# One hybrid gated-recurrence layer with adaptive modulation for prompt and sample tokens

A Trainium2 kernel in Tile, and a series of changes to it. Each change is traced through the code, then its result is given.

The kernel walks the prompt in blocks of 512 tokens, the last block also carrying 64 sample tokens. Each block runs a modulated norm, the HGRN heads (`hg_proj`, `hg_chunks`), a gated recurrence (`rg_in`, `rg_scan`, `rg_out`), an output projection and an eight-group feed-forward part. Large matmuls use a high and a low float32r part of each operand, split on `S` and on `G` or `V`, and accumulate in the PSUM tags `mu`, `md` and `ax`. Their weights stream through `raw` and `w` tiles by DMAs from `Q`. Tracked data dependencies, slot releases, the explicit `gate` edges and `issue_after` order the work, while `sec` ranks choose among the work that is ready.

## The kernel

This version passes the check below.

~~~python
from contextlib import ExitStack, contextmanager
import numpy as np
import concourse.bass as bass
import concourse.tile as tile
from concourse import mybir
from concourse._compat import with_exitstack
F32 = mybir.dt.float32
F32R = mybir.dt.float32r
I32 = mybir.dt.int32
U8 = mybir.dt.uint8
AF = mybir.ActivationFunctionType
ALU = mybir.AluOpType
AX = mybir.AxisListType
PSUM = bass.MemoryType.PSUM
DRAM = bass.MemoryType.DRAM
P = 128
D = 1024
KD = 8
DFF = 4096
NH = 4
BLK = 512
LS = 64
EPS = 1e-6
ADA = [11, 13, 15]
AFIN = [16, 18, 20]
PARTS = [0, 1, 2, 4, 3, 5]
SH1, SC1, G1, SC2, SH2, G2 = range(6)
CFG = dict(hd=2, w=6, raw=3, gr="G",adak=(), proj="GV",proj0="GV", vo="GV", up="VG", down="VV")
KID = [0, 1, 2, 4, 5, 6, 7, 3]
RANK = dict(o0=17, o1=17.1, o2=17.2, o3=17.3, os=17.4, iv=10, p0=12, rgi=14, rgs=14.5, p1=16, og=18, p2=20, p3=22, gr=24, c0=5, c1=6, c2=7, c3=8, cs=9, O=60)
GELU_C = 1.0 / 0.044715
GELU_K = 2.0 * 0.7978845608028654 * 0.044715
def consts():
    ident = np.eye(P, dtype=np.float32)
    masks = np.zeros((P, 7, 64), np.float32)
    s = np.arange(P)[:, None]
    j = np.arange(64)[None, :]
    for l in range(7):
        hs = 1 << l
        masks[:, l] = s // hs == 2 * (j // hs)
    return ident, masks
IN_UNIT = [c for c in range(24)]
def layout(inputs):
    a = {k: np.ascontiguousarray(v) for k, v in inputs.items()}
    d = {k: a[k] for k in ("x_prompt", "x_sample", "state_hgrn", "rg_wa", "rg_wx", "final_gain")}
    names = ("c_prompt", "c_sample", "b_ada", "conv_w", "conv_b", "rg_ba", "rg_bx", "rg_lambda",
             "hg_lb_logits", "hg_norm_gain", "cache_conv", "state_rglru")
    a["b_ada"] = a["b_ada"].reshape(6, D)[PARTS]
    rows = np.concatenate([a[k].reshape(-1, P) for k in names])
    small = np.zeros((P, P), np.float32)
    small[:, :len(rows)] = rows.T
    d["small"] = small
    def cols(w, n):
        return w.reshape(KD, P, -1, n).transpose(2, 1, 0, 3)
    win = a["w_in"][0]
    units = []
    for c in range(0, 24):
        if 8 <= c < 16:
            if c % 2 == 0:
                u = cols(win[:, c * P:(c + 2) * P], 256)[0]
                units += [u[:, 0:4].reshape(P, 1024), u[:, 4:8].reshape(P, 1024)]
        else:
            units.append(cols(win[:, c * P:(c + 1) * P], P)[0].reshape(P, 1024))
    d["w_in"] = np.stack(units)
    d["w_up"] = np.ascontiguousarray(cols(a["w_up"][0], P)).reshape(DFF // P, P, 1024)
    d["w_out"] = np.ascontiguousarray(
        a["w_out"][0].reshape(4, 2, P, 2, 512).transpose(3, 0, 2, 1, 4)).reshape(8, P, 1024)
    d["w_down"] = np.ascontiguousarray(
        a["w_down"][0].reshape(8, 2, 2, P, 2, 512).transpose(0, 4, 1, 3, 2, 5)).reshape(32, P, 1024)
    wa = a["w_ada"][0].reshape(KD, P, 6, KD, P)
    d["w_ada1"] = np.ascontiguousarray(wa[:, :, 0:2].transpose(3, 1, 0, 2, 4)).reshape(KD, P, KD, 2 * P)
    d["w_ada2"] = np.ascontiguousarray(wa[:, :, PARTS[2:]].transpose(2, 0, 1, 3, 4)).reshape(4, KD, P, D)
    d["ident"], d["masks"] = consts()
    return d
@with_exitstack
def hymba_step(ctx: ExitStack, tc: tile.TileContext, i: dict, o: dict):
    nc = tc.nc
    V, S, G, T, Q = nc.vector, nc.scalar, nc.gpsimd, nc.tensor, nc.sync
    SEQ = i["x_prompt"].shape[1]
    NB = SEQ // BLK
    xp = i["x_prompt"][0]
    xs = i["x_sample"][0]
    w_ada1, w_ada2, w_in, w_out = i["w_ada1"], i["w_ada2"], i["w_in"], i["w_out"]
    w_up, w_down = i["w_up"], i["w_down"]
    EG = dict(G=G, V=V)[CFG["gr"]]
    EP = [dict(G=G, V=V)[x] for x in CFG["proj"]]
    EP0 = [dict(G=G, V=V)[x] for x in CFG["proj0"]]
    EU = [dict(G=G, V=V)[x] for x in CFG["up"]]
    EV = [dict(G=G, V=V)[x] for x in CFG["vo"]]
    ED = [dict(G=G, V=V)[x] for x in CFG["down"]]
    def pool(name, bufs, **k):
        return ctx.enter_context(tc.tile_pool(name=name, bufs=bufs, **k))
    cst = pool("cst", 1)
    xtp = pool("xtp", 1)
    mgp = pool("mgp", 2)
    wp = pool("wp", CFG["w"])
    rawp = pool("rawp", CFG["raw"])
    vop = pool("vop", 5)
    hdp = pool("hdp", CFG["hd"])
    xap = pool("xap", 2)
    rowp = pool("rowp", 2)
    smp = pool("smp", 7)
    adp = pool("adp", 1)
    pmu = pool("pmu", 3, space=PSUM)
    pmd = pool("pmd", 2, space=PSUM)
    pax = pool("pax", 3, space=PSUM)
    dr = pool("dr", 1, space=DRAM)
    x2d = dr.tile([SEQ + LS, D], F32, name="x2d")
    gscr = dr.tile([4, D], F32, name="gscr")
    if CFG.get("show"):
        print("SBUF left", nc.sbuf_bytes_remaining)
    with tc.high_priority(offset=tc.cur_priority + 1000):
        cols = cst.tile([P, P], F32, name="cols")
        Q.dma_start(cols, i["small"])
        ident = cst.tile([P, P], F32, name="ident")
        Q.dma_start(ident, i["ident"])
        ones = cst.tile([P, 1], F32, name="ones")
        G.memset(ones, 1.0)
        silc = cst.tile([P, 2, KD], F32, name="silc")
        sg = cst.tile([P, 2 * KD], F32, name="silc_sg")
        S.activation(sg, cols[:, 0:16], AF.Sigmoid)
        V.tensor_mul(silc.rearrange("p a k -> p (a k)"), cols[:, 0:16], sg)
        V.tensor_scalar(cols[:, 24:32], cols[:, 24:32], 1.0, None, op0=ALU.add)
        V.tensor_scalar(cols[:, 40:48], cols[:, 40:48], 1.0, None, op0=ALU.add)
    masks = cst.tile([P, 7, 64], U8, name="masks")
    rgw = cst.tile([P, 4, 2, P], F32, name="rgw")
    Sst_s = cst.tile([P, NH, P], F32, name="Sst_s")
    lbt = cst.tile([P, 6, 4], F32, name="lbt")
    lb, omlb, momlb = lbt[:, 0], lbt[:, 1], lbt[:, 2]
    spt = cst.tile([P, 6, 4], F32, name="spt")
    sp8, msp8 = spt[:, 0], spt[:, 1]
    def gate_consts():
        mx, e0, e1 = lbt[:, 3], lbt[:, 4], lbt[:, 5]
        V.tensor_max(mx, cols[:, 96:100], cols[:, 100:104])
        V.tensor_sub(e0, cols[:, 96:100], mx)
        V.tensor_sub(e1, cols[:, 100:104], mx)
        S.activation(lbt[:, 4:6], lbt[:, 4:6], AF.Exp)
        V.tensor_add(mx, e0, e1)
        V.reciprocal(mx, mx)
        V.tensor_mul(lb, e0, mx)
        V.tensor_scalar(omlb, lb, -1.0, 1.0, op0=ALU.mult, op1=ALU.add)
        V.tensor_scalar(momlb, lb, -1.0, None, op0=ALU.add)
        z, w, w2, acc = (spt[:, n] for n in range(2, 6))
        lam = cols[:, 92:96]
        V.tensor_scalar(w, lam, -1.0, None, op0=ALU.mult)
        V.tensor_tensor(z, lam, w, op=ALU.min)
        S.activation(z, z, AF.Exp)
        V.tensor_scalar_max(sp8, w, 0.0)
        V.tensor_scalar(w, z, 2.0, None, op0=ALU.add)
        V.reciprocal(w, w)
        V.tensor_mul(w, w, z)
        V.tensor_mul(w2, w, w)
        V.tensor_scalar(acc, w2, 2.0 / 17.0, 2.0 / 15.0, op0=ALU.mult, op1=ALU.add)
        for n in (13, 11, 9, 7, 5, 3, 1):
            V.tensor_mul(acc, acc, w2)
            V.tensor_scalar(acc, acc, 2.0 / n, None, op0=ALU.add)
        V.tensor_mul(acc, acc, w)
        V.tensor_add(sp8, sp8, acc)
        V.tensor_scalar(sp8, sp8, 8.0, None, op0=ALU.mult)
        V.tensor_scalar(msp8, sp8, -1.0, None, op0=ALU.mult)
    def load_small():
        mraw = xap.tile([P, 7, 64], F32, tag="xa", name="mraw")
        Q.dma_start(mraw, i["masks"])
        G.tensor_copy(masks, mraw)
        G.memset(rgw, 0.0)
        for m, nm in enumerate(("rg_wa", "rg_wx")):
            for hf in range(2):
                Q.dma_start(
                    rgw[hf * 64:hf * 64 + 64, :, m, hf * 64:hf * 64 + 64],
                    i[nm][0].rearrange("(c h) a b -> h a c b", h=2)[hf],
                )
        Q.dma_start(Sst_s, i["state_hgrn"][0, 0].rearrange("h d v -> d h v"))
    Sst = cst.tile([P, NH, P], F32, name="Sst")
    carry = cst.tile([P, 4, 3], F32, name="carry")
    hcol = cst.tile([P, 4], F32, name="hcol")
    hcol_s = cst.tile([P, 4], F32, name="hcol_s")
    carry_s = cst.tile([P, 4, 3], F32, name="carry_s")
    modc = cst.tile([P, 6, 2, KD], F32, name="modc")
    def split_raw(raw, eng):
        wt = wp.tile([P, 2, 1024], F32R, tag="w", name="wt")
        S.copy(wt[:, 0], raw)
        eng.tensor_tensor(wt[:, 1], raw, wt[:, 0].bitcast(F32), op=ALU.subtract)
        return wt
    def load_raw(src, pool_=None, tag="raw", after=None):
        raw = (pool_ or rawp).tile([P, 1024], F32, tag=tag, name="raw")
        d = Q.dma_start(raw, src)
        if after is not None:
            gate(d, after)
        return raw
    def unit(wmat, u, nco, eng):
        return split_raw(load_raw(wmat[u]), eng).rearrange("p a (k c) -> p a k c", c=nco)
    acc0 = []
    HL = ((0, 0), (0, 1), (1, 0))
    def ada_sum(acc, raw, which, k0, n):
        for k in range(n):
            ck = silc[:, which, k0 + k:k0 + k + 1]
            if k0 + k < 2:
                V.tensor_scalar(acc[:, k % 2], raw[:, k], ck, None, op0=ALU.mult)
            else:
                V.scalar_tensor_tensor(acc[:, k % 2], raw[:, k], ck, acc[:, k % 2], op0=ALU.mult, op1=ALU.add)
    def ada_fin(acc, which, j):
        V.tensor_add(acc[:, 0], acc[:, 0], acc[:, 1])
        ps = pax.tile([P, 512], F32, tag="ax", name="ps_ada")
        for m in range(2):
            mm = T.matmul(ps[:, m:m + 1], lhsT=acc[:, 0, m * P:(m + 1) * P], rhs=ones, start=True, stop=True)
        V.tensor_add(modc[:, 0:2, which, j], ps[:, 0:2], cols[:, 16 + j:32 + j:8])
        return mm
    def ada_first(which):
        accs = adp.tile([P, 2, 2, 2 * P], F32, tag="ada", name="ada_acc")
        for j in range(KD):
            acc = accs[:, j % 2]
            for k0 in (0, 4):
                raw = load_raw(w_ada1[j][:, k0:k0 + 4].rearrange("p k c -> p (k c)"), vop, "vo", *acc0)
                ada_sum(acc, raw.rearrange("p (k c) -> p k c", k=4), which, k0, 4)
                if k0 == 0 and j:
                    ada_fin(accs[:, 1 - j % 2], which, j - 1)
                yield
        ada_fin(acc, which, KD - 1)
    def ada_part(part, which, after=None):
        acc = (rowp if after else adp).tile([P, D], F32, tag="row" if after else "ada", name="ada_acc")
        for k in range(KD):
            src = w_ada2[part - 2, k]
            if after:
                raw = load_raw(src, *((vop, "vo") if k % 2 else (adp, "ada")), after[0])
            else:
                raw = load_raw(src, vop, "vo", *acc0)
            ck = silc[:, which, k:k + 1]
            if k == 0:
                V.tensor_scalar(acc, raw, ck, None, op0=ALU.mult)
            elif after and k in CFG["adak"]:
                S.mul(raw, raw, ck)
                G.tensor_add(acc, acc, raw)
            else:
                V.scalar_tensor_tensor(acc, raw, ck, acc, op0=ALU.mult, op1=ALU.add)
            yield
        ps = pax.tile([P, 512], F32, tag="ax", name="ps_ada")
        for k in range(KD):
            T.matmul(ps[:, k:k + 1], lhsT=acc[:, k * P:(k + 1) * P], rhs=ones, start=True, stop=True)
        mc = modc[:, part, which]
        V.tensor_add(mc, ps[:, 0:KD], cols[:, 16 + part * 8:24 + part * 8])
        if part in (G1, G2):
            ps = pax.tile([P, 512], F32, tag="ax", name="ps_row")
            T.transpose(ps[:KD, :P], mc, ident)
            gr = smp.tile([KD, P], F32, tag="grow", name="grow", bufs=1)
            V.tensor_copy(gr, ps[:KD, :P])
            r = (part == G2) * 2 + which
            Q.dma_start(gscr[r].rearrange("(k p) -> k p", p=P), gr)
    def row_load(src, n=P, after=None):
        t = rowp.tile([P, 1028], F32, tag="row", name="row")
        t = t[:, :D]
        d = Q.dma_start(t[:n], src.partition_broadcast(n))
        if after is not None:
            gate(d, after)
        return t
    def rsqrt(ms, n, nn):
        y = smp.tile([P, 8], F32, tag="rsq", name="rsq")
        t = smp.tile([P, 8], F32, tag="rst", name="rst")
        p = smp.tile([P, 8], F32, tag="rsp", name="rsp")
        yi = y.bitcast(I32)
        V.tensor_scalar(yi[:n, :nn], ms[:n, :nn].bitcast(I32), -0.5, float(0x5F3759DF), op0=ALU.mult, op1=ALU.add)
        y, t, p = y[:n, :nn], t[:n, :nn], p[:n, :nn]
        if nn == 1:
            V.scalar_tensor_tensor(t, y, ms[:n, :1], y, op0=ALU.mult, op1=ALU.mult)
        else:
            V.tensor_mul(t, y, y)
            V.tensor_mul(t, t, ms[:n, :nn])
        V.tensor_scalar(t, t, -1.0, 1.0, op0=ALU.mult, op1=ALU.add)
        V.tensor_scalar(p, t, 63.0 / 256.0, None, op0=ALU.mult)
        for cf in (35.0 / 128.0, 5.0 / 16.0, 3.0 / 8.0, 0.5):
            V.scalar_tensor_tensor(p, p, cf, t, op0=ALU.add, op1=ALU.mult)
        V.scalar_tensor_tensor(y, p, 1.0, y, op0=ALU.add, op1=ALU.mult)
        return y
    def rms_rstd(x, junk, n):
        ss = smp.tile([P, 8], F32, tag="ss", name="ss")
        S.activation(junk[:n], x[:n], AF.Square, accum_out=ss[:n, 0:1])
        V.tensor_scalar(ss[:n, 0:1], ss[:n, 0:1], 1.0 / D, EPS, op0=ALU.mult, op1=ALU.add)
        return rsqrt(ss, n, 1)
    def norm_T(xn, hn, XT, t0, n, which, psc, psh):
        hv = hn.rearrange("p (k t) -> p k t", t=P)
        for hf in range(2):
            ps = pax.tile([P, 512], F32, tag="ax", name="ps_T")
            for q in range(4):
                k = hf * 4 + q
                T.transpose(ps[:, q * P:q * P + n], xn[:n, k * P:(k + 1) * P], ident[:n, :n])
            for q in range(4):
                k = hf * 4 + q
                sc, sh = modc[:, psc, which, k:k + 1], modc[:, psh, which, k:k + 1]
                if q % 2:
                    V.tensor_scalar(hv[:, k, :n], ps[:, q * P:q * P + n], sc, sh, op0=ALU.mult, op1=ALU.add)
                else:
                    S.activation(hv[:, k, :n], ps[:, q * P:q * P + n], AF.Identity, scale=sc, bias=sh)
            ks = slice(hf * 4, hf * 4 + 4)
            S.copy(XT.p[0][:, ks, t0:t0 + n], hv[:, ks, :n])
            V.tensor_tensor(XT.p[1][:, ks, t0:t0 + n], hv[:, ks, :n], XT.p[0][:, ks, t0:t0 + n].bitcast(F32), op=ALU.subtract)
            if which:
                XT.pair(ks)
    class Split:
        def __init__(self, pool, tag, k, name):
            t = pool.tile([P, k, 1216], F32R, tag=tag, name=name)
            self.p, self.s = (t[:, :, 0:576], t[:, :, 640:1216]), t[:, :, 512:640]
        def pair(self, ks):
            G.tensor_copy(self.s[:, ks, LS:], self.p[1][:, ks, BLK:BLK + LS].bitcast(F32))
    class Block:
        pass
    blocks = []
    for b in range(NB):
        B = Block()
        B.b, B.last = b, b == NB - 1
        B.ready, B.late = {}, None
        B.T = BLK + (LS if B.last else 0)
        B.pieces = [(0, 288), (288, 288)] if B.last else [(0, 512)]
        B.toks = [(t * P, P, 0, xp, b * BLK + t * P) for t in range(4)]
        if B.last:
            B.toks = B.toks + [(BLK, LS, 1, xs, 0)]
        B.order = [4, 0, 1, 2, 3] if B.last else [0, 1, 2, 3]
        B.segs = [(0, BLK, 0)] + ([(BLK, LS, 1)] if B.last else [])
        blocks.append(B)
    def rows(tok):
        return P if tok[2] else tok[1]
    def passes(tok, x, k):
        t0, n, which = tok[:3]
        if which:
            return [(x.s[:, k], 0), (x.s[:, k], 1)]
        return [(x.p[q][:, k, t0:t0 + n], a) for a, q in HL]
    def halves(dst, ps, n, which):
        if not which:
            return ps[:n]
        S.copy(dst, ps[n:2 * n])
        V.tensor_tensor(dst, dst, ps[:n], op=ALU.add)
        return dst
    def cuts(B):
        for p0, pn in B.pieces:
            for s0, sn, which in B.segs:
                a, e = max(p0, s0), min(p0 + pn, s0 + sn)
                if a < e:
                    yield (p0, pn), which, a, e
    def gate(dma, ins):
        tc.add_manual_dep(dma.ins, ins.ins.name,
                          mybir.DependencyInfo(mybir.DependencyClass.Sync, mybir.DependencyReason.DATA),
                          reason="late load")
    def phase_A(B, after=None):
        B.XT = Split(xtp, "xt", KD, "XT1")
        for t0, n, which, src, r0 in B.toks:
            x = xap.tile([P, D], F32, tag="xa", name="x_a")
            d = Q.dma_start(x[:n], src[r0:r0 + n])
            if after is not None:
                gate(d, after)
            hd = hdp.tile([P, 2560], F32, tag="hd", name="hd_a")
            rs = rms_rstd(x, hd[:, :D], n)
            V.tensor_scalar(x[:n], x[:n], rs[:n, 0:1], None, op0=ALU.mult)
            norm_T(x, hd[:, 0:D], B.XT, t0, n, which, SC1, SH1)
    def phase_A0(B):
        raw = mgp.tile([P, KD, BLK], F32, tag="mg", name="xT0")
        B.XT = Split(xtp, "xt", KD, "XT1")
        aw = mgp.tile([P, 2, KD, 2 * P], F32, tag="mg", name="ada_w")
        ring = [hdp.tile([P, 2560], F32, tag="hd", name="ada_h")[:, :2048].rearrange("p (k c) -> p k c", k=KD)
                for _ in range(2)] + [aw[:, 0], aw[:, 1]]
        def ada_load(j):
            Q.dma_start(ring[j % 4], w_ada1[j])
        xs0 = [vop.tile([P, D], F32, tag="vo", name="x_a0") for _ in range(4)]
        ss = smp.tile([P, 8], F32, tag="ss", name="ss_a0")
        def stats(t):
            r0 = B.toks[t][4]
            Q.dma_start(xs0[t], xp[r0:r0 + P])
            junk = xap.tile([P, D], F32, tag="xa", name="junk")
            S.activation(junk, xs0[t], AF.Square, accum_out=ss[:, t:t + 1])
        def tok(t, rs):
            x = xs0[t]
            V.tensor_scalar(x, x, rs[:, t:t + 1], None, op0=ALU.mult)
            for hf in range(2):
                ps = pax.tile([P, 512], F32, tag="ax", name="ps_T0")
                for q in range(4):
                    k = hf * 4 + q
                    T.transpose(ps[:, q * P:(q + 1) * P], x[:, k * P:(k + 1) * P], ident)
                S.copy(raw[:, hf * 4:hf * 4 + 4, t * P:(t + 1) * P], ps.rearrange("p (q t) -> p q t", t=P))
        ws, ps = {}, {}
        units = [0, 4, 1, 5, 16, 17]
        def get(n):
            c = units[n]
            ws[c] = unit(w_in, IN_UNIT[c], P, G)
            ps[c] = [pmu, pmu, pmu, pmd, pmd, pax][n].tile([P, 512], F32, tag=["mu", "mu", "mu", "md", "md", "ax"][n], name="ps_in")
        with sec(-1, 0):
            for t in range(4):
                stats(t)
            V.tensor_scalar(ss[:, 0:4], ss[:, 0:4], 1.0 / D, EPS, op0=ALU.mult, op1=ALU.add)
            rs = rsqrt(ss, P, 4)
            for t in range(4):
                tok(t, rs)
        def ada_at(j):
            with sec(-1, [5, 5.3, 5.6, 5.9, 6, 6.1, 6.2, 6.3][j]):
                ada_load(j)
        ada_at(0)
        ada_at(1)
        ada_at(2)
        ada_at(3)
        accs = adp.tile([P, 2, 2, 2 * P], F32, tag="ada", name="ada_acc")
        def chain(j):
            with sec(-1, 10 + j):
                acc = accs[:, j % 2]
                ada_sum(acc, ring[j % 4], 0, 0, KD)
                if j < KD - 4:
                    ada_at(j + 4)
            return acc
        def modulate(j, acc):
            with sec(-1, 10 + j):
                fin = ada_fin(acc, 0, j)
                h, sc, sh = raw[:, j], modc[:, SC1, 0, j:j + 1], modc[:, SH1, 0, j:j + 1]
                S.activation(B.XT.p[0][:, j, :BLK], h, AF.Identity, scale=sc, bias=sh)
                G.tensor_scalar(h, h, sc, sh, op0=ALU.mult, op1=ALU.add)
                B.late = V.tensor_tensor(B.XT.p[1][:, j, :BLK], h, B.XT.p[0][:, j, :BLK].bitcast(F32), op=ALU.subtract)
            return fin
        for n in range(6):
            with sec(-1, [5.1, 5.2, 5.4, 5.5, 5.7, 5.8][n]):
                get(n)
        fin = modulate(0, chain(0))
        for j in range(KD):
            acc = chain(j + 1) if j < KD - 1 else None
            for n in range(6):
                with sec(-1, 10 + j), tc.issue_after(fin.ins):
                    c = units[n]
                    for q, (a, x) in enumerate(HL):
                        mm = T.matmul(ps[c], lhsT=ws[c][:, a, j], rhs=B.XT.p[x][:, j, :BLK],
                                      start=(j == 0 and q == 0), stop=(j == KD - 1 and q == 2))
                if n == 1 and j < KD - 1:
                    with tc.issue_after(mm.ins):
                        fin = modulate(j + 1, acc)
        B.ready = {c: [p] for c, p in ps.items()}
    def proj(B, c0):
        if c0 // P in B.ready:
            return B.ready.pop(c0 // P)
        w = unit(w_in, IN_UNIT[c0 // P], P, (EP if B.b else EP0)[c0 // P % 2])
        out = []
        for p0, pn in B.pieces:
            ps = pmu.tile([P, 512], F32, tag="mu", name="ps_in")
            for k in range(KD):
                for q, (a, x) in enumerate(HL):
                    T.matmul(ps[:, :pn], lhsT=w[:, a, k], rhs=B.XT.p[x][:, k, p0:p0 + pn],
                             start=(k == 0 and q == 0), stop=(k == KD - 1 and q == 2))
            out.append(ps)
        return out
    def pcuts(B, pss):
        for ((p0, pn), which, a, e), in zip(cuts(B)):
            ps = pss[[x[0] for x in B.pieces].index(p0)]
            s0 = B.segs[which][0]
            yield ps[:, a - p0:e - p0], which, a - s0, e - s0
    def rg_tmp(B):
        if B.b == 0:
            return wp.tile([P, 2048], F32, tag="w", name="rgtmp")
        return rowp.tile([P, 1028], F32, tag="row", name="rgtmp")
    def rg_in(B):
        B.rg = []
        for s0, n, which in B.segs:
            r = Block()
            r.n = n
            if which == 0:
                r.X = [xap.tile([P, 2, BLK], F32, tag="xa", name="rgX") for _ in range(2)]
                r.X = [r.X[c // 2][:, c % 2] for c in range(4)]
                rt = mgp.tile([P, 2, 4, BLK], F32, tag="mg", name="rgRT")
                r.R, r.TH = rt[:, 0], rt[:, 1]
                r.carry, r.hcol, r.first = carry, hcol, B.b == 0
            else:
                t = adp.tile([P, D], F32, tag="ada", name="rg_s")
                r.X = [t[:, c * 64:c * 64 + 64] for c in range(4)]
                r.R = t[:, 256:512].rearrange("p (c n) -> p c n", c=4)
                r.TH = t[:, 512:768].rearrange("p (c n) -> p c n", c=4)
                r.tmp = t[:, 768:900]
                r.carry, r.hcol, r.first = carry_s, hcol_s, False
            B.rg.append(r)
        for c in range(4):
            pss = proj(B, 4 * BLK + c * P)
            hd = rg_tmp(B)
            for r in B.rg:
                if r.n == BLK:
                    r.pad, r.xc = hd[:, 0:515], hd[:, 516:1028]
                else:
                    r.pad, r.xc = r.tmp[:, 0:67], r.tmp[:, 68:132]
            for psv, which, a, e in pcuts(B, pss):
                S.copy(B.rg[which].pad[:, 3 + a:3 + e], psv)
            for which, r in enumerate(B.rg):
                n = r.n
                if which:
                    G.tensor_copy(r.pad[:, 0:3], cols[:, 108 + c:120:4])
                elif r.first:
                    G.memset(r.pad[:, 0:3], 0.0)
                else:
                    G.tensor_copy(r.pad[:, 0:3], carry[:, c])
                G.tensor_copy(r.carry[:, c], r.pad[:, n:n + 3])
                S.activation(r.xc, r.pad[:, 0:n], AF.Identity, scale=cols[:, 64 + c:65 + c], bias=cols[:, 80 + c:81 + c])
                for j in range(1, 4):
                    V.scalar_tensor_tensor(r.xc, r.pad[:, j:j + n], cols[:, 64 + 4 * j + c:65 + 4 * j + c], r.xc,
                                           op0=ALU.mult, op1=ALU.add)
                for m, dst in enumerate((r.R[:, c], r.X[c])):
                    ps = pax.tile([P, 512], F32, tag="ax", name="ps_rg")
                    T.matmul(ps[:, :n], lhsT=rgw[:, c, m], rhs=r.xc, start=True, stop=True)
                    ba = 84 + 4 * m + c
                    B.sig = S.activation(dst, ps[:, :n], AF.Sigmoid, bias=cols[:, ba:ba + 1])
                V.tensor_mul(r.X[c], r.X[c], r.xc)
    def rg_scan(B):
        with tc.issue_after(B.sig.ins):
            for r in B.rg:
                for c in range(4):
                    S.activation(r.TH[:, c], r.R[:, c], AF.Tanh, scale=sp8[:, c:c + 1])
                    S.activation(r.R[:, c], r.R[:, c], AF.Exp, scale=msp8[:, c:c + 1])
                    ps = pax.tile([P, 512], F32, tag="ax", name="ps_sq")
                    S.activation(ps[:, :r.n], r.R[:, c], AF.Square)
                    V.scalar_tensor_tensor(r.TH[:, c], ps[:, :r.n], 1.0, r.TH[:, c], op0=ALU.add, op1=ALU.mult)
            for r in B.rg:
                S.activation(r.TH, r.TH, AF.Sqrt)
        for which, r in enumerate(B.rg):
            for c in range(4):
                V.tensor_mul(r.TH[:, c], r.TH[:, c], r.X[c])
                init = cols[:, 120 + c:121 + c] if which else (0.0 if r.first else hcol[:, c:c + 1])
                V.tensor_tensor_scan(r.X[c], r.R[:, c], r.TH[:, c], init, op0=ALU.mult, op1=ALU.add)
                V.tensor_copy(r.hcol[:, c:c + 1], r.X[c][:, r.n - 1:r.n])
    def rg_out(B):
        for c in range(4):
            pss = proj(B, 5 * BLK + c * P)
            hd = rg_tmp(B)
            for psv, which, a, e in pcuts(B, pss):
                s0 = B.segs[which][0]
                u, xx = hd[:, s0 + a:s0 + e], B.rg[which].X[c][:, a:e]
                S.activation(u, psv, AF.Square)
                V.scalar_tensor_tensor(u, u, GELU_C, psv, op0=ALU.add, op1=ALU.mult)
                S.activation(u, u, AF.Sigmoid, scale=GELU_K)
                V.tensor_mul(xx, xx, psv)
                V.tensor_mul(u, u, xx)
            mh, ml = (x[:, c, :B.T] for x in B.mix[1].p)
            S.copy(mh, hd[:, :B.T])
            B.gl = EG.tensor_tensor(ml, hd[:, :B.T], mh.bitcast(F32), op=ALU.subtract)
            if B.last:
                B.mix[1].pair(slice(c, c + 1))
    def hg_vo(B, m):
        if m == 0:
            B.vo = [vop.tile([P, 2, 512], F32, tag="vo", name="vo") for _ in B.toks]
        if True:
            for hf in range(2):
                c0 = (2 + m) * 512 + hf * 256
                ws = [unit(w_in, IN_UNIT[c0 // P] + u, 256, EV[u]) for u in range(2)]
                for ti, (t0, n, which, _, _) in enumerate(B.toks):
                    ps = pmu.tile([P, 512], F32, tag="mu", name="ps_vo")
                    ops = [(k, l, a) for k in range(KD) for l, a in passes(B.toks[ti], B.XT, k)]
                    for q, (k, l, a) in enumerate(ops):
                        T.matmul(ps[:rows(B.toks[ti]), :256], lhsT=l, rhs=ws[k // 4][:, a, k % 4],
                                 start=(q == 0), stop=(q == len(ops) - 1))
                    dst = B.vo[ti][:n, m, hf * 256:hf * 256 + 256]
                    if which:
                        halves(dst, ps[:, :256], n, which)
                        if m:
                            S.activation(ps[:n, :256], dst, AF.Sigmoid)
                            V.tensor_mul(dst, dst, ps[:n, :256])
                    elif m == 0:
                        B.iv = S.copy(dst, ps[:n, :256])
                    else:
                        S.activation(dst, ps[:n, :256], AF.Sigmoid)
                        B.og = V.tensor_mul(dst, dst, ps[:n, :256])
    def hg_group(B, tile_, n, C, which):
        g = Block()
        g.base = tile_
        g.n, g.C, g.nch, g.which = n, C, n // C, which
        g.QP, g.KS, g.PT, g.QT, g.FG = (tile_[:, q * n:(q + 1) * n] for q in range(5))
        g.kh = tile_[:, 4 * n:4 * n + g.nch * P]
        return g
    def hg_proj(B, h):
        pq = proj(B, h * P)
        pf = proj(B, 512 + h * P)
        g = hg_group(B, hdp.tile([P, 2560], F32, tag="hd", name="hd_h"), BLK, P, 0)
        g.heads = [h] * 4
        g.v = B.vo[:4]
        B.hg[h] = g
        if B.last and h == 0:
            B.hg[NH] = hg_group(B, wp.tile([P, 2048], F32, tag="w", name="hg_s"), NH * LS, LS, 1)
            B.hg[NH].heads = list(range(NH))
            B.hg[NH].v = [B.vo[4]] * NH
        for psv, which, a, e in pcuts(B, pq):
            x = B.hg[NH] if which else g
            a, e = a + which * h * LS, e + which * h * LS
            S.activation(x.PT[:, a:e], psv, AF.Sigmoid)
            V.tensor_mul(x.QT[:, a:e], x.PT[:, a:e], psv)
        for psv, which, a, e in pcuts(B, pf):
            x = B.hg[NH] if which else g
            a, e = a + which * h * LS, e + which * h * LS
            S.activation(x.KS[:, a:e], psv, AF.Sigmoid)
    def hg_chunks(B, g):
        C, nch, n = g.C, g.nch, g.n
        QP, KS, FG, QT, PT = g.QP, g.KS, g.FG, g.QT, g.PT
        for h in sorted(set(g.heads)):
            c0 = g.heads.index(h) * C
            sl = slice(c0, c0 + g.heads.count(h) * C)
            V.tensor_scalar(FG[:, sl], KS[:, sl], omlb[:, h:h + 1], lb[:, h:h + 1], op0=ALU.mult, op1=ALU.add)
            G.tensor_scalar(KS[:, sl], KS[:, sl], momlb[:, h:h + 1], omlb[:, h:h + 1], op0=ALU.mult, op1=ALU.add)
        V.tensor_mul(QP, QT, FG)
        ps = pax.tile([P, 512], F32, tag="ax", name="ps_dg")
        for c in range(nch):
            T.matmul(ps[:C, c * C:c * C + C], lhsT=KS[:, c * C:c * C + C], rhs=QT[:, c * C:c * C + C], start=True, stop=True)
        V.tensor_tensor(
            PT[:C].rearrange("p (c t) -> p c t", t=C), ps[:C, :n].rearrange("p (c t) -> p c t", t=C),
            ident[:C, :C].unsqueeze(1).to_broadcast([C, nch, C]), op=ALU.mult)
        tot = FG
        off = 0
        l = 0
        while (1 << l) < C:
            hs = 1 << l
            nb = n // (2 * hs)
            ps = pax.tile([P, 512], F32, tag="ax", name="ps_lv")
            qv = QP.rearrange("p (b two h) -> p b two h", two=2, h=hs)
            kv = KS.rearrange("p (b two h) -> p b two h", two=2, h=hs)
            bc = C // (2 * hs)
            for c in range(nch):
                T.matmul(ps[:C, c * C // 2:(c + 1) * C // 2].rearrange("p (b h) -> p b h", h=hs),
                         lhsT=KS[:, c * C:c * C + C],
                         rhs=qv[:, c * bc:(c + 1) * bc, 1], start=True, stop=True)
            tv = tot[:, :2 * nb].rearrange("p (b two) -> p b two", two=2)
            V.tensor_tensor(qv[:, :, 1], qv[:, :, 1], tv[:, :, 0:1].to_broadcast([P, nb, hs]), op=ALU.mult)
            V.tensor_tensor(kv[:, :, 0], kv[:, :, 0], tv[:, :, 1:2].to_broadcast([P, nb, hs]), op=ALU.mult)
            nt = QT[:, off:off + nb]
            pd = PT[:C].rearrange("p (c b two h) -> p c b two h", c=nch, two=2, h=hs)[:, :, :, 1]
            mk = masks[:C, l, :C // 2].rearrange("p (b h) -> p b h", h=hs).unsqueeze(1).to_broadcast([C, nch, bc, hs])
            V.copy_predicated(pd, mk, ps[:C, :n // 2].rearrange("p (c b h) -> p c b h", c=nch, h=hs))
            V.tensor_tensor(nt, tv[:, :, 0], tv[:, :, 1], op=ALU.mult)
            tot = nt
            off += nb
            l += 1
        ps = pax.tile([P, 512], F32, tag="ax", name="ps_kT")
        for c in range(nch):
            T.transpose(ps[:C, c * P:c * P + P], KS[:, c * C:c * C + C], ident)
        khat = osq = g.kh
        S.copy(khat[:C], ps[:C, :nch * P])
        vh = [g.v[c][:C, 0, g.heads[c] * P:g.heads[c] * P + P] for c in range(nch)]
        psS = pax.tile([P, 512], F32, tag="ax", name="ps_dS")
        for c in range(nch):
            T.matmul(psS[:, c * P:c * P + P], lhsT=khat[:C, c * P:c * P + P], rhs=vh[c], start=True, stop=True)
        pso = pax.tile([P, 512], F32, tag="ax", name="ps_o")
        st = None
        for c in range(nch):
            h = g.heads[c]
            if g.which:
                st = Sst_s[:, h]
            elif c == 0 and B.b:
                st = Sst[:, h]
            po = pso[:C, c * P:c * P + P]
            if st is not None:
                T.matmul(po, lhsT=QP[:, c * C:c * C + C], rhs=st, start=True, stop=False)
            T.matmul(po, lhsT=PT[:C, c * C:c * C + C], rhs=vh[c], start=st is None, stop=True)
            if g.which:
                dst = Sst_s[:, h]
            else:
                dst = Sst[:, h] if c == nch - 1 else KS[:, c * P:c * P + P]
            if st is None:
                V.tensor_copy(dst, psS[:, c * P:c * P + P])
            else:
                V.scalar_tensor_tensor(dst, st, tot[:, c:c + 1], psS[:, c * P:c * P + P], op0=ALU.mult, op1=ALU.add)
            st = dst
        yield
        S.activation(osq[:C], pso[:C, :nch * P], AF.Square)
        ms = smp.tile([P, 8], F32, tag="ss", name="ms_o")
        V.tensor_reduce(ms[:C, :nch], osq[:C].rearrange("p (c v) -> p c v", v=P), axis=AX.X, op=ALU.add)
        V.tensor_scalar(ms[:C, :nch], ms[:C, :nch], 1.0 / P, EPS, op0=ALU.mult, op1=ALU.add)
        rs = rsqrt(ms, C, nch)
        om = khat
        for c in range(nch):
            h = g.heads[c]
            V.scalar_tensor_tensor(om[:C, c * P:c * P + P], pso[:C, c * P:c * P + P], rs[:C, c:c + 1],
                                   g.v[c][:C, 1, h * P:h * P + P], op0=ALU.mult, op1=ALU.mult)
        ps = pax.tile([P, 512], F32, tag="ax", name="ps_oT")
        for c in range(nch):
            T.transpose(ps[:, c * C:c * C + C], om[:C, c * P:c * P + P], ident[:C, :C])
        for h in sorted(set(g.heads)):
            c0 = g.heads.index(h) * C
            nn = g.heads.count(h) * C
            gn = cols[:, 104 + h:105 + h]
            m0 = BLK if g.which else 0
            mh, ml = (x[:, h, m0:m0 + nn] for x in B.mix[0].p)
            S.activation(mh, ps[:, c0:c0 + nn], AF.Copy, scale=gn)
            V.scalar_tensor_tensor(ml, ps[:, c0:c0 + nn], gn, mh.bitcast(F32), op0=ALU.mult, op1=ALU.subtract)
            if g.which:
                B.mix[0].pair(slice(h, h + 1))
    def phase_O(B):
        kid = KID
        rows_g = {}
        for t in B.toks:
            if t[2] not in rows_g:
                rows_g[t[2]] = row_load(gscr[t[2]], t[1], B.gl)
        B.XT = Split(xtp, "xt", KD, "XT2")
        B.x2 = []
        for t0, n, which, src, r0 in B.toks:
            x = vop.tile([P, D], F32, tag="vo", name="x2")
            gate(Q.dma_start(x[:n], src[r0:r0 + n]), B.og)
            B.x2.append(x)
        for half in range(2):
            ws = {}
            for k2 in range(4):
                r0 = [0, 2, 4, 6][k2]
                ws[r0] = unit(w_out, half * 4 + r0 // 2, 512, V)
            for ti, (t0, n, which, src, r0) in enumerate(B.toks):
                ps = pmd.tile([P, 512], F32, tag="md", name="ps_y")
                ops = [(k, l, a) for k in kid for l, a in passes(B.toks[ti], B.mix[k // 4], k % 4)]
                for q, (k, l, a) in enumerate(ops):
                    T.matmul(ps[:rows(B.toks[ti])], lhsT=l, rhs=ws[k - k % 2][:, a, k % 2],
                             start=(q == 0), stop=(q == len(ops) - 1))
                hd = hdp.tile([P, 2560], F32, tag="hd", name="hd_o")
                sl = slice(half * 512, half * 512 + 512)
                x2 = B.x2[ti]
                V.tensor_tensor(hd[:n, sl], halves(hd[:n, sl], ps, n, which), rows_g[which][:n, sl], op=ALU.mult)
                V.tensor_tensor(x2[:n, sl], x2[:n, sl], hd[:n, sl], op=ALU.add)
                if half:
                    d0 = SEQ if which else r0
                    Q.dma_start(x2d[d0:d0 + n], x2[:n])
                    rs = rms_rstd(x2, hd[:, :D], n)
                    xn = hd[:, D:2 * D]
                    V.tensor_scalar(xn[:n], x2[:n], rs[:n, 0:1], None, op0=ALU.mult)
                    norm_T(xn, hd[:, 0:D], B.XT, t0, n, which, SC2, SH2)
    def phase_U(B, g):
        gt = Split(mgp, "mg", 4, "gt")
        hd = hdp.tile([P, 2560], F32, tag="hd", name="hd_u")
        pieces = B.pieces
        if g == 0 and len(pieces) == 1:
            pieces = [(0, 256), (256, 256)]
        ws = {}
        if g == 0:
            todo = [(c, p) for p in pieces for c in range(4)]
        else:
            todo = [(c, p) for c in range(4) for p in pieces]
        for c, (p0, pn) in todo:
            if c not in ws:
                ws[c] = unit(w_up, g * 4 + c, P, EU[c % 2])
            w = ws[c]
            ps = pmu.tile([P, 512], F32, tag="mu", name="ps_u")
            for k in range(KD):
                for q, (a, x) in enumerate(HL):
                    T.matmul(ps[:, :pn], lhsT=w[:, a, k], rhs=B.XT.p[x][:, k, p0:p0 + pn],
                             start=(k == 0 and q == 0), stop=(k == KD - 1 and q == 2))
            r = hd[:, c * 576 + p0:c * 576 + p0 + pn]
            S.activation(r, ps[:, :pn], AF.Relu)
            gh = gt.p[0][:, c, p0:p0 + pn]
            S.activation(gh, r, AF.Square)
            V.tensor_mul(r, r, r)
            B.ulast = V.tensor_tensor(gt.p[1][:, c, p0:p0 + pn], r, gh.bitcast(F32), op=ALU.subtract)
            if p0 + pn > BLK:
                gt.pair(slice(c, c + 1))
        return gt
    def phase_D(B, g, gt):
        lastg = g == DFF // 512 - 1
        if g == 0:
            B.acc = [vop.tile([P, D], F32, tag="vo", name="acc") for _ in B.toks]
        if lastg:
            rows2 = {}
            if B.last:
                rows2[1] = row_load(gscr[3], LS, B.ulast)
            fg = row_load(i["final_gain"], P, B.ulast)
            rows2[0] = row_load(gscr[2], P, B.ulast)
        ws = {}
        if lastg:
            todo = [(ti, half) for ti in B.order for half in range(2)]
        else:
            todo = [(ti, half) for half in range(2) for ti in B.order]
        for ti, half in todo:
            if half not in ws:
                ws[half] = [unit(w_down, g * 4 + half * 2 + u, 512, ED[u]) for u in range(2)]
            sl = slice(half * 512, half * 512 + 512)
            t0, n, which, src, r0 = B.toks[ti]
            ac = B.acc[ti]
            if lastg and half == 0:
                ss = smp.tile([P, 8], F32, tag="ss", name="ss_f")
                hd = hdp.tile([P, 2560], F32, tag="hd", name="hd_f")
                phase_F0(B, ti, rows2[which], hd)
            ps = pmd.tile([P, 512], F32, tag="md", name="ps_d")
            ops = [(c, l, a) for c in range(4) for l, a in passes(B.toks[ti], gt, c)]
            nr = rows(B.toks[ti])
            for q, (c, l, a) in enumerate(ops):
                T.matmul(ps[:nr], lhsT=l, rhs=ws[half][c // 2][:, a, c % 2], start=(q == 0), stop=(q == len(ops) - 1))
            if g == 0:
                acc0[:] = [S.copy(ac[:nr, sl], ps[:nr])]
            elif not lastg:
                V.tensor_tensor(ac[:nr, sl], ac[:nr, sl], ps[:nr], op=ALU.add)
            else:
                V.tensor_tensor(hd[:n, sl], halves(hd[:n, sl], ps, n, which), rows2[which][:n, sl], op=ALU.mult)
                V.tensor_tensor(ac[:n, sl], ac[:n, sl], hd[:n, sl], op=ALU.add)
                S.activation(hd[:n, sl], ac[:n, sl], AF.Square, accum_out=ss[:n, half:half + 1])
                if half:
                    phase_F(B, ti, fg, ss)
    def phase_F0(B, ti, g2, hd):
        t0, n, which, src, r0 = B.toks[ti]
        ac = B.acc[ti]
        x2 = xap.tile([P, D], F32, tag="xa", name="x2r")
        d0 = SEQ if which else r0
        gate(Q.dma_start(x2[:n], x2d[d0:d0 + n]), B.ulast)
        if which:
            S.copy(hd[:n, :D], ac[n:2 * n])
            V.tensor_add(ac[:n], ac[:n], hd[:n, :D])
        V.tensor_mul(ac[:n], ac[:n], g2[:n])
        V.tensor_add(ac[:n], ac[:n], x2[:n])
    def phase_F(B, ti, fg, ss):
        t0, n, which, src, r0 = B.toks[ti]
        ac = B.acc[ti]
        V.tensor_add(ss[:n, 0:1], ss[:n, 0:1], ss[:n, 1:2])
        V.tensor_scalar(ss[:n, 0:1], ss[:n, 0:1], 1.0 / D, EPS, op0=ALU.mult, op1=ALU.add)
        rs = rsqrt(ss, n, 1)
        dst = o["y_sample"][0] if which else o["y_prompt"][0, r0:r0 + n]
        for sl in (slice(0, 512), slice(512, 1024)):
            V.scalar_tensor_tensor(ac[:n, sl], ac[:n, sl], rs[:n, 0:1], fg[:n, sl], op0=ALU.mult, op1=ALU.mult)
            Q.dma_start(dst[:, sl], ac[:n, sl])
    def run(gens, n):
        while n and gens:
            n -= 1
            if next(gens[0], 0) == 0:
                gens.pop(0)
    @contextmanager
    def sec(b, rank):
        base = 1000000 * (b + 1) + int(1000 * (RANK[rank] if isinstance(rank, str) else rank))
        with tc.high_priority(offset=tc.cur_priority - base):
            yield
    def hg_mix(B, h, ra, rb):
        it = hg_chunks(B, B.hg[h])
        with sec(B.b, ra):
            next(it)
        with sec(B.b, rb):
            for _ in it:
                pass
    ivl = []
    ada_p = [ada_part(p, 0, None if blocks[0].last else ivl) for p in range(2, 5)]
    ada_s = [ada_part(G2, 0), ada_first(1)] + [ada_part(p, 1) for p in range(2, 6)]
    if blocks[0].last:
        run([ada_first(0)], 99)
        run(ada_s, 99)
        phase_A(blocks[0])
    else:
        phase_A0(blocks[0])
    with sec(-1, 500):
        load_small()
        with tc.issue_after(blocks[0].late.ins) if blocks[0].late else ExitStack():
            gate_consts()
    for B in blocks:
        b = B.b
        B.hg = {}
        B.mix = [Split(mgp, "mg", 4, "mix")]
        with sec(b, "iv"):
            hg_vo(B, 0)
            ivl.append(B.iv)
        with sec(b, "og"):
            hg_vo(B, 1)
        for h in range(2):
            with sec(b, f"p{h}"):
                hg_proj(B, h)
            hg_mix(B, h, f"c{h}", f"o{h}")
        with sec(b, "rgi"):
            rg_in(B)
        with sec(b, "rgs"):
            rg_scan(B)
        for h in range(2, 4):
            with sec(b, f"p{h}"):
                hg_proj(B, h)
            hg_mix(B, h, f"c{h}", f"o{h}")
        if B.last:
            hg_mix(B, NH, "cs", "os")
        if ada_p:
            for n in range(3):
                with sec(b, ADA[n]):
                    run(ada_p, 8)
                with sec(b, AFIN[n]):
                    next(ada_p.pop(0), None)
        B.mix.append(Split(mgp, "mg", 4, "mix"))
        with sec(b, "gr"):
            rg_out(B)
        if B.last:
            Q.dma_start(o["S_p"][0, 0].rearrange("h d v -> d h v"), Sst)
            Q.dma_start(o["S_s"][0, 0].rearrange("h d v -> d h v"), Sst_s)
            with nc.allow_non_contiguous_dma(reason="small state outputs"):
                Q.dma_start(o["h_p"][0, 0].rearrange("(c p) -> p c", p=P), hcol)
                Q.dma_start(o["h_s"][0, 0].rearrange("(c p) -> p c", p=P), hcol_s)
                for c in range(4):
                    Q.dma_start(o["cb_p"][0, 0, :, c * P:(c + 1) * P].rearrange("j p -> p j"), carry[:, c])
                    Q.dma_start(o["cb_s"][0, 0, :, c * P:(c + 1) * P].rearrange("j p -> p j"), carry_s[:, c])
        with sec(b, "O"):
            phase_O(B)
        NG = DFF // 512
        gts = []
        for g in range(NG + 1):
            if g < NG:
                with sec(b, 110 + 10 * g):
                    gts.append(phase_U(B, g))
            if g == NG - 1 and not B.last:
                with sec(b, 182):
                    phase_A(blocks[b + 1], B.ulast)
            if g:
                with sec(b, 115 + 10 * g):
                    phase_D(B, g - 1, gts[g - 1])
                with sec(b, 116 + 10 * g):
                    if 1 < g < 7 and not B.last:
                        run(ada_s, -(-64 // (5 * (NB - 1))))
def out_specs(seq):
    return [("y_prompt", (1, seq, D)), ("y_sample", (1, LS, D)), ("S_p", (1, 1, NH, P, P)),
            ("h_p", (1, 1, 512)), ("cb_p", (1, 1, 3, 512)), ("S_s", (1, 1, NH, P, P)),
            ("h_s", (1, 1, 512)), ("cb_s", (1, 1, 3, 512))]
def kernel(**inputs):
    import concourse.bacc as _bacc
    from concourse.bass_utils import run_bass_kernel_spmd as _run
    nc = _bacc.Bacc("TRN2", target_bir_lowering=False, num_devices=1)
    arrays, ins, outs = {}, {}, {}
    for name, a in layout(inputs).items():
        arrays[f"in_{name}_dram"] = a
        ins[name] = nc.dram_tensor(f"in_{name}_dram", a.shape, mybir.dt.from_np(a.dtype), kind="ExternalInput").ap()
    specs = out_specs(inputs["x_prompt"].shape[1])
    for name, shape in specs:
        outs[name] = nc.dram_tensor(f"out_{name}_dram", shape, F32, kind="ExternalOutput").ap()
    with tile.TileContext(nc) as tc:
        hymba_step(tc, ins, outs)
    r = _run(nc, [arrays], core_ids=[0])
    return tuple(r.results[0][f"out_{name}_dram"] for name, _ in specs)
~~~

## The check

Each version is built for the chip and then run in the instruction-level simulator with its race detector on. The run must end, and the outputs must be finite and agree with the reference within bounds. A version can fail by a data race (a PSUM bank conflict among them), a semaphore race, a deadlock, NaN or inf, wrong values, a read of memory that it has not written, or a refusal by the build. The simulator fills memory that was never written with NaN and refuses most reads of bytes that still belong to an earlier tile. Tile gives a tile its slot at its first write; tiles of one tag take their slots in the order in which the code first writes them, while other ready work may be reordered; a deadlock over slots is found when the kernel is built.

## Change 1, to the kernel above

~~~diff
--- before.py
+++ after.py
@@ -25,9 +25,10 @@
 AFIN = [16, 18, 20]
 PARTS = [0, 1, 2, 4, 3, 5]
 SH1, SC1, G1, SC2, SH2, G2 = range(6)
-CFG = dict(hd=2, w=6, raw=3, gr="G",adak=(), proj="GV",proj0="GV", vo="GV", up="VG", down="VV")
+CFG = dict(hd=2, w=6, raw=3, gr="G",adak=(),blk=32, proj="GV",proj0="GV", vo="GV", up="VG", down="VV")
 KID = [0, 1, 2, 4, 5, 6, 7, 3]
-RANK = dict(o0=17, o1=17.1, o2=17.2, o3=17.3, os=17.4, iv=10, p0=12, rgi=14, rgs=14.5, p1=16, og=18, p2=20, p3=22, gr=24, c0=5, c1=6, c2=7, c3=8, cs=9, O=60)
+RANK = dict(p0=10, p1=12, iv=14, og=16, rgi=18, rgs=20.5, p2=20, p3=22, gr=24, o3=5, o0=7, o1=7.1, o2=7.2, os=7.4,
+            c0=5, c1=6, c2=7, c3=8, cs=9, O=60)
 GELU_C = 1.0 / 0.044715
 GELU_K = 2.0 * 0.7978845608028654 * 0.044715
 def consts():
~~~

The change replaces the `RANK` table, which sets the priorities of each block's stages, and adds a `blk` entry to `CFG` that no code reads. Two things are to be checked: whether tiles of shared tags such as `w`, `hd` and `vo` still get slots without a cycle of waits, and whether the `ada_part` loads gated on `B.iv` can wait for it without blocking `hg_vo`.

A rank enters only through `sec`, as a priority; the order in which each tag's tiles are first written stays that of the code. In block 0, `get` leaves units 0, 4 and 1 in all three `mu` slots, and `hg_vo` stands before the `hg_proj` calls that read them. Those calls take their sums from `B.ready`, need no `w` tile, and write `hd` tiles whose two slots `ring` gives up after `chain(5)`. Nothing there needs `hg_vo`. The six `w` slots come free after the `j = 7` matmuls, and `B.vo` takes four of five `vo` slots. No circle closes.

`B.iv` is the last copy of `hg_vo(B, 0)` and is in `ivl` before `ada_part` first runs. It needs four `raw` loads and slots of `w`, `mu` and `vo`. The gated loads use the one `ada` slot for even `k` and the fifth `vo` slot for odd `k`, behind `B.vo` in tag order. Each becomes ready only once `B.iv` is scheduled, so it cannot stand in front of a load that `B.iv` needs.

Verdict: it passes the check.

Result: the version passed the check.

## Change 2, on top of change 1

~~~diff
--- before.py
+++ after.py
@@ -607,9 +607,15 @@
             kv = KS.rearrange("p (b two h) -> p b two h", two=2, h=hs)
             bc = C // (2 * hs)
             for c in range(nch):
-                T.matmul(ps[:C, c * C // 2:(c + 1) * C // 2].rearrange("p (b h) -> p b h", h=hs),
-                         lhsT=KS[:, c * C:c * C + C],
-                         rhs=qv[:, c * bc:(c + 1) * bc, 1], start=True, stop=True)
+                if hs >= CFG["blk"]:
+                    for j in range(bc):
+                        r0 = 2 * hs * j
+                        T.matmul(ps[r0:r0 + hs, c * hs:c * hs + hs], lhsT=kv[:, c * bc + j, 0],
+                                 rhs=qv[:, c * bc + j, 1], start=True, stop=True)
+                else:
+                    T.matmul(ps[:C, c * C // 2:(c + 1) * C // 2].rearrange("p (b h) -> p b h", h=hs),
+                             lhsT=KS[:, c * C:c * C + C],
+                             rhs=qv[:, c * bc:(c + 1) * bc, 1], start=True, stop=True)
             tv = tot[:, :2 * nb].rearrange("p (b two) -> p b two", two=2)
             V.tensor_tensor(qv[:, :, 1], qv[:, :, 1], tv[:, :, 0:1].to_broadcast([P, nb, hs]), op=ALU.mult)
             V.tensor_tensor(kv[:, :, 0], kv[:, :, 0], tv[:, :, 1:2].to_broadcast([P, nb, hs]), op=ALU.mult)
~~~

For levels with `hs >= CFG["blk"]`, the change computes only the key-half by query-half block of each pair, writing it to partitions `r0:r0 + hs` and packed columns of `ps`. Two things are to be checked: whether `kv[:, c * bc + j, 0]` and `qv[:, c * bc + j, 1]` select the block that belongs at `r0`, and whether every element of `ps` that `copy_predicated` reads is written where it is expected.

`kv` and `qv` split a row as `(b two h)`, so index `c * bc + j` starts at position `c * C + 2 * hs * j`. Half 0 of `kv` is the keys at `r0` to `r0 + hs - 1` of chunk `c`, and half 1 of `qv` the queries after them. As `lhsT`, the keys become output partitions `r0:r0 + hs`. The selection is right.

Levels 0 to 4 of a prompt head write `ps[:128, :256]` whole. Level 5, `hs = 32`, has `bc = 2` and writes only partitions 0–31 and 64–95, columns 0–127. The unchanged `copy_predicated` reads `ps[:C, :n // 2]`, 128 partitions by 256 columns. What this tile left unwritten still belongs to an earlier level's `ps_lv`, whose slot among the three of `ax` it took. The read is refused there, in the first head.

The same line holds a second fault: it expects chunk `c`, block `j` at column `c * 64 + j * 32`, but the matmul put it at `c * 32`. A chip would compute a wrong `PT`; the refusal comes first, at the read itself.

Verdict: it reads memory that it has not written, or goes out of bounds.

Result: the version read memory that it had not written, or went out of bounds.

~~~text
RuntimeError: Attempt to read data for psum tensor ps_lv_1101 (id: 45) accessed memory that's potentially conflicting with
  - ps_lv_1083 (line 605, id: 43)
~~~

## Change 3, on top of change 1

~~~diff
--- before.py
+++ after.py
@@ -21,13 +21,18 @@
 BLK = 512
 LS = 64
 EPS = 1e-6
-ADA = [11, 13, 15]
-AFIN = [16, 18, 20]
+ADA = [20.5, 17.9, 15]
+AFIN = [25.5, 22.9, 20]
 PARTS = [0, 1, 2, 4, 3, 5]
 SH1, SC1, G1, SC2, SH2, G2 = range(6)
-CFG = dict(hd=2, w=6, raw=3, gr="G",adak=(),blk=32, proj="GV",proj0="GV", vo="GV", up="VG", down="VV")
+CFG = dict(hd=2, w=6, raw=3, gr="G",adak=(), f0="GGGGG",blk=32, proj="GV",proj0="GV", vo0="GG",  vo="GG", up="VG", down="VV")
+KX = ["u0", "w0", "w1", "u1", "w2", "w3", "u2", "u3", "w4", "u4", "w5", "u5", "u6", "u7"]
+KA = [17.5, 21.7, 26.5, 31, 35.3, 39.6, 43.9, 48.2]
+KW = [19.6, 22, 24.3, 26.6, 33.5, 38]
 KID = [0, 1, 2, 4, 5, 6, 7, 3]
 RANK = dict(p0=10, p1=12, iv=14, og=16, rgi=18, rgs=20.5, p2=20, p3=22, gr=24, o3=5, o0=7, o1=7.1, o2=7.2, os=7.4,
+            c0=5, c1=6, c2=7, c3=8, cs=9, O=60)
+RANK0 = dict(p0=10, p1=12, iv=14, og=16, rgi=18, rgs=20.5, p2=20, p3=22, gr=24, o3=5, o0=7, o1=7.1, o2=7.2, os=7.4,
             c0=5, c1=6, c2=7, c3=8, cs=9, O=60)
 GELU_C = 1.0 / 0.044715
 GELU_K = 2.0 * 0.7978845608028654 * 0.044715
~~~

The change moves the ranks in `ADA` and `AFIN`, so that earlier `ada_p` parts rank behind later ones, and adds constants that no code reads yet. Two things are to be checked: whether the `row`, `ada` and `vo` tiles of `ada_part` get slots without a cycle of waits, and whether `modc` and `gscr` are written before `phase_O` reads them.

Parts 2, 3 and 4 keep their code order, so their `row` accumulators, `ada` loads (even `k`) and `vo` loads (odd `k`) are first written in that order, whatever the ranks. The first two accumulators fill both `row` slots. Part 4, ranked 15, waits until the eight closing matmuls of part 2, ranked 25.5, have read `acc`. Its `k = 0` and `k = 1` loads may meanwhile hold the `ada` slot and the fifth `vo` slot, but parts 2 and 3 come before it in both tags, and those matmuls need only `acc`, `ones` and an `ax` slot. No circle closes.

`phase_O` reads `gscr[0]` through `row_load`, and the `SC2` and `SH2` columns of `modc` through `norm_T`. Their writers in `ada_part` are traced before `phase_O`, so each read depends on its write. Ranks 25.5, 22.9 and 20 also precede `O=60`.

One entry is live: `vo="GG"` puts every weight-split subtraction of `hg_vo` on `G`. They touch `raw` and `wt`, both in SBUF, which `G` can access.

Verdict: it passes the check.

Result: the version passed the check.

## Change 4, on top of change 3

~~~diff
--- before.py
+++ after.py
@@ -46,6 +46,22 @@
         masks[:, l] = s // hs == 2 * (j // hs)
     return ident, masks
 IN_UNIT = [c for c in range(24)]
+def first_order():
+    out, t, todo = [], KA[0] + 1, [(j, n) for j in range(KD) for n in range(6)]
+    rows, fin = {0: KA[0] + 3.5}, 1
+    while todo:
+        ready = [(j, n) for j, n in todo if j in rows and rows[j] <= t and KW[n] <= t]
+        if fin < KD and KA[fin] <= t:
+            out.append((fin, -1))
+            rows[fin] = t + 3.5
+            fin, t = fin + 1, t + 0.45
+        elif ready:
+            out.append(ready[0])
+            todo.remove(ready[0])
+            t += 0.64
+        else:
+            t += 0.1
+    return out
 def layout(inputs):
     a = {k: np.ascontiguousarray(v) for k, v in inputs.items()}
     d = {k: a[k] for k in ("x_prompt", "x_sample", "state_hgrn", "rg_wa", "rg_wx", "final_gain")}
@@ -93,6 +109,7 @@
     EP0 = [dict(G=G, V=V)[x] for x in CFG["proj0"]]
     EU = [dict(G=G, V=V)[x] for x in CFG["up"]]
     EV = [dict(G=G, V=V)[x] for x in CFG["vo"]]
+    EV0 = [dict(G=G, V=V)[x] for x in CFG["vo0"]]
     ED = [dict(G=G, V=V)[x] for x in CFG["down"]]
     def pool(name, bufs, **k):
         return ctx.enter_context(tc.tile_pool(name=name, bufs=bufs, **k))
@@ -372,7 +389,10 @@
             S.activation(junk, xs0[t], AF.Square, accum_out=ss[:, t:t + 1])
         def tok(t, rs):
             x = xs0[t]
-            V.tensor_scalar(x, x, rs[:, t:t + 1], None, op0=ALU.mult)
+            if t % 2:
+                S.mul(x, x, rs[:, t:t + 1])
+            else:
+                V.tensor_scalar(x, x, rs[:, t:t + 1], None, op0=ALU.mult)
             for hf in range(2):
                 ps = pax.tile([P, 512], F32, tag="ax", name="ps_T0")
                 for q in range(4):
@@ -393,12 +413,10 @@
             for t in range(4):
                 tok(t, rs)
         def ada_at(j):
-            with sec(-1, [5, 5.3, 5.6, 5.9, 6, 6.1, 6.2, 6.3][j]):
+            with sec(-1, KX.index(f"u{j}") / 10 + 5):
                 ada_load(j)
-        ada_at(0)
-        ada_at(1)
-        ada_at(2)
-        ada_at(3)
+        for j in range(4):
+            ada_at(j)
         accs = adp.tile([P, 2, 2, 2 * P], F32, tag="ada", name="ada_acc")
         def chain(j):
             with sec(-1, 10 + j):
@@ -412,24 +430,23 @@
                 fin = ada_fin(acc, 0, j)
                 h, sc, sh = raw[:, j], modc[:, SC1, 0, j:j + 1], modc[:, SH1, 0, j:j + 1]
                 S.activation(B.XT.p[0][:, j, :BLK], h, AF.Identity, scale=sc, bias=sh)
-                G.tensor_scalar(h, h, sc, sh, op0=ALU.mult, op1=ALU.add)
+                S.activation(h, h, AF.Identity, scale=sc, bias=sh)
                 B.late = V.tensor_tensor(B.XT.p[1][:, j, :BLK], h, B.XT.p[0][:, j, :BLK].bitcast(F32), op=ALU.subtract)
             return fin
         for n in range(6):
-            with sec(-1, [5.1, 5.2, 5.4, 5.5, 5.7, 5.8][n]):
+            with sec(-1, KX.index(f"w{n}") / 10 + 5):
                 get(n)
-        fin = modulate(0, chain(0))
-        for j in range(KD):
-            acc = chain(j + 1) if j < KD - 1 else None
-            for n in range(6):
-                with sec(-1, 10 + j), tc.issue_after(fin.ins):
-                    c = units[n]
+        mm = modulate(0, chain(0))
+        for j, n in first_order():
+            with tc.issue_after(mm.ins):
+                if n < 0:
+                    mm = modulate(j, chain(j))
+                    continue
+                c = units[n]
+                with sec(-1, 10 + j):
                     for q, (a, x) in enumerate(HL):
                         mm = T.matmul(ps[c], lhsT=ws[c][:, a, j], rhs=B.XT.p[x][:, j, :BLK],
                                       start=(j == 0 and q == 0), stop=(j == KD - 1 and q == 2))
-                if n == 1 and j < KD - 1:
-                    with tc.issue_after(mm.ins):
-                        fin = modulate(j + 1, acc)
         B.ready = {c: [p] for c, p in ps.items()}
     def proj(B, c0):
         if c0 // P in B.ready:
@@ -541,7 +558,7 @@
         if True:
             for hf in range(2):
                 c0 = (2 + m) * 512 + hf * 256
-                ws = [unit(w_in, IN_UNIT[c0 // P] + u, 256, EV[u]) for u in range(2)]
+                ws = [unit(w_in, IN_UNIT[c0 // P] + u, 256, (EV if B.b else EV0)[u]) for u in range(2)]
                 for ti, (t0, n, which, _, _) in enumerate(B.toks):
                     ps = pmu.tile([P, 512], F32, tag="mu", name="ps_vo")
                     ops = [(k, l, a) for k in range(KD) for l, a in passes(B.toks[ti], B.XT, k)]
@@ -612,9 +629,15 @@
             kv = KS.rearrange("p (b two h) -> p b two h", two=2, h=hs)
             bc = C // (2 * hs)
             for c in range(nch):
-                T.matmul(ps[:C, c * C // 2:(c + 1) * C // 2].rearrange("p (b h) -> p b h", h=hs),
-                         lhsT=KS[:, c * C:c * C + C],
-                         rhs=qv[:, c * bc:(c + 1) * bc, 1], start=True, stop=True)
+                if hs >= CFG["blk"]:
+                    for j in range(bc):
+                        r0 = 2 * hs * j
+                        T.matmul(ps[r0:r0 + hs, c * hs:c * hs + hs], lhsT=kv[:, c * bc + j, 0],
+                                 rhs=qv[:, c * bc + j, 1], start=True, stop=True)
+                else:
+                    T.matmul(ps[:C, c * C // 2:(c + 1) * C // 2].rearrange("p (b h) -> p b h", h=hs),
+                             lhsT=KS[:, c * C:c * C + C],
+                             rhs=qv[:, c * bc:(c + 1) * bc, 1], start=True, stop=True)
             tv = tot[:, :2 * nb].rearrange("p (b two) -> p b two", two=2)
             V.tensor_tensor(qv[:, :, 1], qv[:, :, 1], tv[:, :, 0:1].to_broadcast([P, nb, hs]), op=ALU.mult)
             V.tensor_tensor(kv[:, :, 0], kv[:, :, 0], tv[:, :, 1:2].to_broadcast([P, nb, hs]), op=ALU.mult)
@@ -793,8 +816,9 @@
         if which:
             S.copy(hd[:n, :D], ac[n:2 * n])
             V.tensor_add(ac[:n], ac[:n], hd[:n, :D])
-        V.tensor_mul(ac[:n], ac[:n], g2[:n])
-        V.tensor_add(ac[:n], ac[:n], x2[:n])
+        E = dict(G=G, V=V)[CFG["f0"][B.order.index(ti)]]
+        E.tensor_mul(ac[:n], ac[:n], g2[:n])
+        E.tensor_add(ac[:n], ac[:n], x2[:n])
     def phase_F(B, ti, fg, ss):
         t0, n, which, src, r0 = B.toks[ti]
         ac = B.acc[ti]
@@ -812,7 +836,7 @@
                 gens.pop(0)
     @contextmanager
     def sec(b, rank):
-        base = 1000000 * (b + 1) + int(1000 * (RANK[rank] if isinstance(rank, str) else rank))
+        base = 1000000 * (b + 1) + int(1000 * ((RANK if b else RANK0)[rank] if isinstance(rank, str) else rank))
         with tc.high_priority(offset=tc.cur_priority - base):
             yield
     def hg_mix(B, h, ra, rb):
~~~

The change orders the first projections by `first_order`, moves several elementwise steps between engines, and computes large `hg_chunks` levels as separate blocks in packed columns of `ps`. Two things are to be checked: whether `first_order` keeps each unit's matmuls in ascending `j`, each after `modulate(j)`, and whether every element of `ps` that `copy_predicated` reads is written where it is expected.

`todo` is sorted by `(j, n)`, and an entry is ready when `rows[j] <= t` and `KW[n] <= t`. `rows` grows with `j`, so whenever `(j, n)` is ready, any unissued smaller `j` of that `n` is ready and stands before it. For `j > 0`, `rows[j]` is set only where `(j, -1)` is appended, and `modulate(0, chain(0))` precedes the list. Each unit therefore runs from 0 to 7, each step after its `modulate(j)`.

In `hg_chunks`, levels 0 to 4 of a prompt head write `ps[:128, :256]` whole. Level 5 has `hs = 32` and `bc = 2`, and its matmuls write only partitions 0–31 and 64–95, columns 0–127. `copy_predicated` still reads `ps[:C, :n // 2]`, all 128 partitions and 256 columns. The remainder still belongs to an earlier level's `ps_lv` in that `ax` slot, so the first prompt head is stopped at this read.

That line also expects chunk `c`, block `j` at column `c * 64 + j * 32`, where the matmul used `c * 32`; a chip would get a wrong `PT`. The refusal precedes any comparison of values.

Verdict: it reads memory that it has not written, or goes out of bounds.

Result: the version read memory that it had not written, or went out of bounds.

~~~text
RuntimeError: Attempt to read data for psum tensor ps_lv_1101 (id: 45) accessed memory that's potentially conflicting with
  - ps_lv_1083 (line 627, id: 43)
~~~

## Change 5, on top of change 3

~~~diff
--- before.py
+++ after.py
@@ -46,6 +46,22 @@
         masks[:, l] = s // hs == 2 * (j // hs)
     return ident, masks
 IN_UNIT = [c for c in range(24)]
+def first_order():
+    out, t, todo = [], KA[0] + 1, [(j, n) for j in range(KD) for n in range(6)]
+    rows, fin = {0: KA[0] + 3.5}, 1
+    while todo:
+        ready = [(j, n) for j, n in todo if j in rows and rows[j] <= t and KW[n] <= t]
+        if fin < KD and KA[fin] <= t:
+            out.append((fin, -1))
+            rows[fin] = t + 3.5
+            fin, t = fin + 1, t + 0.45
+        elif ready:
+            out.append(ready[0])
+            todo.remove(ready[0])
+            t += 0.64
+        else:
+            t += 0.1
+    return out
 def layout(inputs):
     a = {k: np.ascontiguousarray(v) for k, v in inputs.items()}
     d = {k: a[k] for k in ("x_prompt", "x_sample", "state_hgrn", "rg_wa", "rg_wx", "final_gain")}
@@ -412,24 +428,23 @@
                 fin = ada_fin(acc, 0, j)
                 h, sc, sh = raw[:, j], modc[:, SC1, 0, j:j + 1], modc[:, SH1, 0, j:j + 1]
                 S.activation(B.XT.p[0][:, j, :BLK], h, AF.Identity, scale=sc, bias=sh)
-                G.tensor_scalar(h, h, sc, sh, op0=ALU.mult, op1=ALU.add)
+                S.activation(h, h, AF.Identity, scale=sc, bias=sh)
                 B.late = V.tensor_tensor(B.XT.p[1][:, j, :BLK], h, B.XT.p[0][:, j, :BLK].bitcast(F32), op=ALU.subtract)
             return fin
         for n in range(6):
-            with sec(-1, [5.1, 5.2, 5.4, 5.5, 5.7, 5.8][n]):
+            with sec(-1, KX.index(f"w{n}") / 10 + 5):
                 get(n)
-        fin = modulate(0, chain(0))
-        for j in range(KD):
-            acc = chain(j + 1) if j < KD - 1 else None
-            for n in range(6):
-                with sec(-1, 10 + j), tc.issue_after(fin.ins):
-                    c = units[n]
+        mm = modulate(0, chain(0))
+        for j, n in first_order():
+            with tc.issue_after(mm.ins):
+                if n < 0:
+                    mm = modulate(j, chain(j))
+                    continue
+                c = units[n]
+                with sec(-1, 10 + j):
                     for q, (a, x) in enumerate(HL):
                         mm = T.matmul(ps[c], lhsT=ws[c][:, a, j], rhs=B.XT.p[x][:, j, :BLK],
                                       start=(j == 0 and q == 0), stop=(j == KD - 1 and q == 2))
-                if n == 1 and j < KD - 1:
-                    with tc.issue_after(mm.ins):
-                        fin = modulate(j + 1, acc)
         B.ready = {c: [p] for c, p in ps.items()}
     def proj(B, c0):
         if c0 // P in B.ready:
@@ -793,8 +808,9 @@
         if which:
             S.copy(hd[:n, :D], ac[n:2 * n])
             V.tensor_add(ac[:n], ac[:n], hd[:n, :D])
-        V.tensor_mul(ac[:n], ac[:n], g2[:n])
-        V.tensor_add(ac[:n], ac[:n], x2[:n])
+        E = dict(G=G, V=V)[CFG["f0"][B.order.index(ti)]]
+        E.tensor_mul(ac[:n], ac[:n], g2[:n])
+        E.tensor_add(ac[:n], ac[:n], x2[:n])
     def phase_F(B, ti, fg, ss):
         t0, n, which, src, r0 = B.toks[ti]
         ac = B.acc[ti]
@@ -812,7 +828,7 @@
                 gens.pop(0)
     @contextmanager
     def sec(b, rank):
-        base = 1000000 * (b + 1) + int(1000 * (RANK[rank] if isinstance(rank, str) else rank))
+        base = 1000000 * (b + 1) + int(1000 * ((RANK if b else RANK0)[rank] if isinstance(rank, str) else rank))
         with tc.high_priority(offset=tc.cur_priority - base):
             yield
     def hg_mix(B, h, ra, rb):
~~~

The change issues the first projections in the order `first_order` computes, does the second modulation on `S`, and moves the `phase_F0` multiply and add to `G`. Two things are to be checked: whether each `ps[c]` accumulates in ascending `j`, each step after `modulate(j)`, and whether the order that `issue_after` fixes lets `ring` reloads, `ws` and `ax` tiles become available without a cycle of waits.

`todo` is sorted by `(j, n)`; an entry needs `rows[j] <= t` and `KW[n] <= t`. `rows` grows with `j`, so a smaller `j` of the same `n` is always taken first. For `j > 0`, `rows[j]` exists only after `(j, -1)` is appended, and `modulate(0, chain(0))` precedes the list; the list opens `(0, 0)`, `(1, -1)`, `(0, 1)`. Each `ps[c]` thus opens at `j = 0`, closes at `j = 7`, and finds its rows of `XT` modulated. The second `S.activation` overwrites `h` after the first has read it, and `V` subtracts after both.

`issue_after` ties only `T` instructions to the previous `mm`. The reload for `j + 4` waits for the `ada_sum` of `j` in the same `chain(j)`. Six `w` slots hold six units, whose splits need no matmul. Unit 17 keeps one `ax` slot; each `ps_ada` uses another until `V.tensor_add` into `modc`. Every wait points back along the list.

`phase_F0` on `G` touches `ac`, `g2` and `x2`, all in SBUF; the Trainium skill's page "PSUM — Partial Sum Buffer" bars GpSimd only from PSUM. `RANK0` equals `RANK`.

Verdict: it passes the check.

Result: the version passed the check.
